# Tidying of the semaphore declarations in norm1, rwkv_prepare and gated_mlp, and of one helper's signature

A Trainium2 kernel in raw Bass, reviewed for correctness before it was run.

## The reference

~~~python
import jax, jax.numpy as jnp
from jax import lax
import numpy as np
D_MODEL = 1024
BATCH = 1
SEQ = 1024
DEPTH = 1
DEC_BATCH = 8
DEC_SEQ = 8
PAST_LEN = 1024
PAGE_SIZE = 128
HEAD_DIM = 64
RWKV_HEADS = 4
RWKV_W = RWKV_HEADS * HEAD_DIM
W_LORA = 32
A_LORA = 32
G_LORA = 64
RWKV_PROJ = 3 * RWKV_W + W_LORA + A_LORA + G_LORA
GN_EPS = 64e-5
GMLP_GROUPS = 4
GMLP_W = GMLP_GROUPS * HEAD_DIM
CHUNK = 128
LN_EPS = 1e-5
SB_HEADS = 8
SB_W = SB_HEADS * HEAD_DIM
Q_BLOCK = 128
SB_BIAS_INIT = -6.0
D_MIX = RWKV_W + GMLP_W + SB_W
P_TOTAL = RWKV_PROJ + 2 * GMLP_W + 3 * SB_W
N_GROUPS = 4
EXPERTS_PER_GROUP = 4
N_EXPERTS = N_GROUPS * EXPERTS_PER_GROUP
TOP_K = 2
D_EXPERT = 256
N_MOD = 6
RMS_EPS = 1e-6
kernel_name = "hymba_rwkv7_gmlp_stickbreak_hmoe_step"
def rms_norm(x, g):
    x32 = x.astype(jnp.float32)
    y = x32 * lax.rsqrt(jnp.mean(x32 * x32, axis=-1, keepdims=True) + RMS_EPS)
    return (y * g.astype(jnp.float32)).astype(x.dtype)
def rwkv_step(S, inp):
    r, dec, k, v, a_vec, b_vec = inp
    Sa = jnp.einsum('bhij,bhj->bhi', S, a_vec)
    S = S * dec[:, :, None, :] + Sa[..., None] * b_vec[:, :, None, :] + v[..., None] * k[:, :, None, :]
    y = jnp.einsum('bhij,bhj->bhi', S, r)
    return S, y
def rwkv_mix(p, p_prev, S0, mu, w0, w_up, a0, a_up, g_up, k_k, k_a, r_k, ln_g, ln_b):
    B, T, _ = p.shape
    f32 = jnp.float32
    prev = jnp.concatenate([p_prev[:, None, :].astype(p.dtype), p[:, :-1]], axis=1)
    ps = p + mu * (prev - p)
    o = 3 * RWKV_W
    r = ps[..., 0:RWKV_W]
    k = ps[..., RWKV_W:2 * RWKV_W]
    v = ps[..., 2 * RWKV_W:o]
    wd = ps[..., o:o + W_LORA]
    ad = ps[..., o + W_LORA:o + W_LORA + A_LORA]
    gd = ps[..., o + W_LORA + A_LORA:]
    w = -jax.nn.softplus(-(w0 + jnp.tanh(wd) @ w_up).astype(f32)) - 0.5
    decay = jnp.exp(-jnp.exp(w))
    a = jax.nn.sigmoid((a0 + ad @ a_up).astype(f32))
    g = jax.nn.sigmoid(gd) @ g_up
    def heads(t):
        return t.astype(f32).reshape(B, T, RWKV_HEADS, HEAD_DIM)
    kk = heads(k * k_k)
    kk = kk * lax.rsqrt(jnp.maximum(jnp.sum(kk * kk, axis=-1, keepdims=True), 1e-24))
    ah = heads(a)
    kh = heads(k) * (1.0 + (ah - 1.0) * k_a.reshape(RWKV_HEADS, HEAD_DIM).astype(f32))
    rh, vh, dh = heads(r), heads(v), heads(decay)
    a_vec = -kk
    b_vec = kk * ah
    xs = tuple(jnp.swapaxes(t, 0, 1) for t in (rh, dh, kh, vh, a_vec, b_vec))
    S, y = lax.scan(rwkv_step, S0.astype(f32), xs)
    y = jnp.swapaxes(y, 0, 1)
    mean = jnp.mean(y, axis=-1, keepdims=True)
    var = jnp.mean(jnp.square(y - mean), axis=-1, keepdims=True)
    y = (y - mean) * lax.rsqrt(var + GN_EPS)
    y = y * ln_g.reshape(RWKV_HEADS, HEAD_DIM).astype(f32) + ln_b.reshape(RWKV_HEADS, HEAD_DIM).astype(f32)
    bonus = jnp.sum(rh * kh * r_k.astype(f32), axis=-1, keepdims=True) * vh
    out = ((y + bonus).reshape(B, T, RWKV_W) * g.astype(f32)).astype(p.dtype)
    return out, S.astype(S0.dtype), p[:, -1]
def gmlp_mix(u, v, ln_g, ln_b, ws, bs):
    B, T, _ = u.shape
    f32 = jnp.float32
    u = jax.nn.gelu(u)
    v = jax.nn.gelu(v).astype(f32).reshape(B, T, GMLP_GROUPS, HEAD_DIM)
    mean = jnp.mean(v, axis=-1, keepdims=True)
    var = jnp.mean(jnp.square(v - mean), axis=-1, keepdims=True)
    v = (v - mean) * lax.rsqrt(var + LN_EPS)
    v = v * ln_g.reshape(GMLP_GROUPS, HEAD_DIM).astype(f32) + ln_b.reshape(GMLP_GROUPS, HEAD_DIM).astype(f32)
    n_chunks = -(-T // CHUNK)
    pad = n_chunks * CHUNK - T
    vp = jnp.pad(v, ((0, 0), (0, pad), (0, 0), (0, 0))).reshape(B, n_chunks, CHUNK, GMLP_GROUPS, HEAD_DIM)
    wm = ws.astype(f32) * jnp.tril(jnp.ones((CHUNK, CHUNK), f32))
    mixed = jnp.einsum('gts,bnsgc->bntgc', wm, vp) + jnp.swapaxes(bs.astype(f32), 0, 1)[None, None, :, :, None]
    mixed = mixed.reshape(B, n_chunks * CHUNK, GMLP_W)[:, :T]
    y = (u.astype(f32) * mixed).astype(u.dtype)
    return y, v.reshape(B, T, GMLP_W).astype(u.dtype)
def sb_block(q, k, v, q_pos, k_pos, bias):
    f32 = jnp.float32
    z = jnp.einsum('bqhd,bkhd->bhqk', q.astype(f32), k.astype(f32)) * (HEAD_DIM ** -0.5)
    z = z + bias.astype(f32)[None, :, None, None]
    mask = k_pos[None, :] < q_pos[:, None]
    log_not = jnp.where(mask, jax.nn.log_sigmoid(-z), 0.0)
    shifted = jnp.concatenate([log_not[..., 1:], jnp.zeros_like(log_not[..., :1])], axis=-1)
    tail = lax.cumsum(shifted, axis=3, reverse=True)
    A = jnp.where(mask, jnp.exp(jax.nn.log_sigmoid(z) + tail), 0.0)
    return jnp.einsum('bhqk,bkhd->bqhd', A, v.astype(f32)).astype(q.dtype)
def sb_sweep(q, k_all, v_all, q_offset, bias):
    Tq = q.shape[1]
    outs = []
    for s0 in range(0, Tq, Q_BLOCK):
        s1 = min(s0 + Q_BLOCK, Tq)
        kend = q_offset + s1
        q_pos = q_offset + jnp.arange(s0, s1)
        k_pos = jnp.arange(kend)
        outs.append(sb_block(q[:, s0:s1], k_all[:, :kend], v_all[:, :kend], q_pos, k_pos, bias))
    return jnp.concatenate(outs, axis=1)
def hier_moe(h, rg_w, rg_b, re_w, re_b, wg, wu, wd):
    f32 = jnp.float32
    N = h.shape[0]
    pg = jax.nn.softmax((h @ rg_w + rg_b).astype(f32), axis=-1)
    pg_top, g_idx = lax.top_k(pg, 1)
    el = (h @ re_w + re_b).astype(f32).reshape(N, N_GROUPS, EXPERTS_PER_GROUP)
    el = jnp.take_along_axis(el, g_idx[:, :, None], axis=1)[:, 0]
    pe = jax.nn.softmax(el, axis=-1)
    pe_top, e_idx = lax.top_k(pe, TOP_K)
    pe_top = pe_top / jnp.sum(pe_top, axis=-1, keepdims=True)
    gate = pg_top * pe_top
    ids = g_idx * EXPERTS_PER_GROUP + e_idx
    dense_w = jnp.sum(jax.nn.one_hot(ids, N_EXPERTS, dtype=f32) * gate[..., None], axis=1)
    hid = jax.nn.silu(jnp.einsum('nd,edf->nef', h, wg)) * jnp.einsum('nd,edf->nef', h, wu)
    hid = hid * dense_w[:, :, None].astype(h.dtype)
    return jnp.einsum('nef,efd->nd', hid, wd)
def trunk_layer(x, c, lw, rwkv_S0, rwkv_shift0, past_k, past_v):
    B, T, _ = x.shape
    mod = (jax.nn.silu(c) @ lw['w_mod'] + lw['b_mod']).reshape(B, N_MOD, 1, D_MODEL)
    shift1, scale1, gate1, shift2, scale2, gate2 = (mod[:, i] for i in range(N_MOD))
    h = rms_norm(x, lw['norm1_g']) * (1.0 + scale1) + shift1
    p = h @ lw['w_in']
    o = RWKV_PROJ
    p_rwkv = p[..., :o]
    g_u = p[..., o:o + GMLP_W]
    g_v = p[..., o + GMLP_W:o + 2 * GMLP_W]
    o = o + 2 * GMLP_W
    q = p[..., o:o + SB_W].reshape(B, T, SB_HEADS, HEAD_DIM)
    k = p[..., o + SB_W:o + 2 * SB_W].reshape(B, T, SB_HEADS, HEAD_DIM)
    v = p[..., o + 2 * SB_W:o + 3 * SB_W].reshape(B, T, SB_HEADS, HEAD_DIM)
    y_rwkv, S_new, shift_new = rwkv_mix(p_rwkv, rwkv_shift0, rwkv_S0, lw['rwkv_mu'], lw['rwkv_w0'], lw['rwkv_w_up'],
                                        lw['rwkv_a0'], lw['rwkv_a_up'], lw['rwkv_g_up'], lw['rwkv_k_k'],
                                        lw['rwkv_k_a'], lw['rwkv_r_k'], lw['rwkv_ln_g'], lw['rwkv_ln_b'])
    y_gmlp, v_rows = gmlp_mix(g_u, g_v, lw['gmlp_ln_g'], lw['gmlp_ln_b'], lw['gmlp_ws'], lw['gmlp_bs'])
    if past_k is None:
        k_all, v_all, q_off = k, v, 0
    else:
        k_all = jnp.concatenate([past_k.astype(k.dtype), k], axis=1)
        v_all = jnp.concatenate([past_v.astype(v.dtype), v], axis=1)
        q_off = past_k.shape[1]
    y_sb = sb_sweep(q, k_all, v_all, q_off, lw['sb_bias']).reshape(B, T, SB_W)
    mixed = jnp.concatenate([y_rwkv, y_gmlp, y_sb], axis=-1) @ lw['w_out']
    x = x + gate1 * mixed
    h2 = rms_norm(x, lw['norm2_g']) * (1.0 + scale2) + shift2
    moe = hier_moe(h2.reshape(B * T, D_MODEL), lw['router_g_w'], lw['router_g_b'], lw['router_e_w'],
                   lw['router_e_b'], lw['exp_wg'], lw['exp_wu'], lw['exp_wd']).reshape(B, T, D_MODEL)
    x = x + gate2 * moe
    return x, S_new, shift_new, k, v, v_rows
def setup_inputs(seed: int = 0) -> dict:
    key = jax.random.key(seed)
    ks = iter(jax.random.split(key, 64))
    f32 = jnp.float32
    def nrm(shape, scale=1.0):
        return scale * jax.random.normal(next(ks), shape, f32)
    n_pages = PAST_LEN // PAGE_SIZE
    n_pool = (DEC_BATCH * n_pages * 5) // 4
    x_prompt = nrm((BATCH, SEQ, D_MODEL))
    x_sample = nrm((DEC_BATCH, DEC_SEQ, D_MODEL))
    cache_k = nrm((DEPTH, n_pool, PAGE_SIZE, SB_HEADS, HEAD_DIM))
    cache_v = nrm((DEPTH, n_pool, PAGE_SIZE, SB_HEADS, HEAD_DIM))
    page_table = jax.random.permutation(next(ks), n_pool)[:DEC_BATCH * n_pages].reshape(DEC_BATCH, n_pages).astype(jnp.int32)
    state_rwkv = nrm((DEPTH, DEC_BATCH, RWKV_HEADS, HEAD_DIM, HEAD_DIM), 0.1)
    state_rwkv_shift = nrm((DEPTH, DEC_BATCH, RWKV_PROJ))
    c_prompt = nrm((BATCH, D_MODEL))
    c_sample = nrm((DEC_BATCH, D_MODEL))
    b_mod = nrm((DEPTH, N_MOD, D_MODEL), 0.02).at[:, 2].add(1.0).at[:, 5].add(1.0).reshape(DEPTH, N_MOD * D_MODEL)
    return {
        'x_prompt': x_prompt,
        'x_sample': x_sample,
        'cache_k': cache_k,
        'cache_v': cache_v,
        'page_table': page_table,
        'state_rwkv': state_rwkv,
        'state_rwkv_shift': state_rwkv_shift,
        'c_prompt': c_prompt,
        'c_sample': c_sample,
        'norm1_g': 1.0 + nrm((DEPTH, D_MODEL), 0.02),
        'norm2_g': 1.0 + nrm((DEPTH, D_MODEL), 0.02),
        'w_mod': nrm((DEPTH, D_MODEL, N_MOD * D_MODEL), 0.1 * D_MODEL ** -0.5),
        'b_mod': b_mod,
        'w_in': nrm((DEPTH, D_MODEL, P_TOTAL), D_MODEL ** -0.5),
        'rwkv_mu': jax.random.uniform(next(ks), (DEPTH, RWKV_PROJ), f32),
        'rwkv_w0': jax.random.uniform(next(ks), (DEPTH, RWKV_W), f32, -6.5, -1.5),
        'rwkv_w_up': nrm((DEPTH, W_LORA, RWKV_W), 0.1),
        'rwkv_a0': nrm((DEPTH, RWKV_W), 0.1),
        'rwkv_a_up': nrm((DEPTH, A_LORA, RWKV_W), 0.1),
        'rwkv_g_up': nrm((DEPTH, G_LORA, RWKV_W), G_LORA ** -0.5),
        'rwkv_k_k': 0.85 + nrm((DEPTH, RWKV_W), 0.02),
        'rwkv_k_a': 1.0 + nrm((DEPTH, RWKV_W), 0.02),
        'rwkv_r_k': nrm((DEPTH, RWKV_HEADS, HEAD_DIM), 0.1),
        'rwkv_ln_g': 1.0 + nrm((DEPTH, RWKV_W), 0.02),
        'rwkv_ln_b': nrm((DEPTH, RWKV_W), 0.01),
        'gmlp_ln_g': 1.0 + nrm((DEPTH, GMLP_W), 0.02),
        'gmlp_ln_b': nrm((DEPTH, GMLP_W), 0.01),
        'gmlp_ws': nrm((DEPTH, GMLP_GROUPS, CHUNK, CHUNK), CHUNK ** -0.5),
        'gmlp_bs': 1.0 + nrm((DEPTH, GMLP_GROUPS, CHUNK), 0.02),
        'sb_bias': SB_BIAS_INIT + nrm((DEPTH, SB_HEADS), 0.3),
        'w_out': nrm((DEPTH, D_MIX, D_MODEL), D_MIX ** -0.5),
        'router_g_w': nrm((DEPTH, D_MODEL, N_GROUPS), D_MODEL ** -0.5),
        'router_g_b': nrm((DEPTH, N_GROUPS), 0.01),
        'router_e_w': nrm((DEPTH, D_MODEL, N_EXPERTS), D_MODEL ** -0.5),
        'router_e_b': nrm((DEPTH, N_EXPERTS), 0.01),
        'exp_wg': nrm((DEPTH, N_EXPERTS, D_MODEL, D_EXPERT), D_MODEL ** -0.5),
        'exp_wu': nrm((DEPTH, N_EXPERTS, D_MODEL, D_EXPERT), D_MODEL ** -0.5),
        'exp_wd': nrm((DEPTH, N_EXPERTS, D_EXPERT, D_MODEL), D_EXPERT ** -0.5),
        'final_g': 1.0 + nrm((D_MODEL,), 0.02),
    }
def reference(x_prompt, x_sample, cache_k, cache_v, page_table, state_rwkv, state_rwkv_shift, c_prompt, c_sample,
              norm1_g, norm2_g, w_mod, b_mod, w_in, rwkv_mu, rwkv_w0, rwkv_w_up, rwkv_a0, rwkv_a_up, rwkv_g_up,
              rwkv_k_k, rwkv_k_a, rwkv_r_k, rwkv_ln_g, rwkv_ln_b, gmlp_ln_g, gmlp_ln_b, gmlp_ws, gmlp_bs, sb_bias,
              w_out, router_g_w, router_g_b, router_e_w, router_e_b, exp_wg, exp_wu, exp_wd, final_g):
    B = x_prompt.shape[0]
    DB = x_sample.shape[0]
    n_pages = page_table.shape[1]
    xp, xs = x_prompt, x_sample
    kp_l, vp_l, ks_l, vs_l = [], [], [], []
    Sp_l, shp_l, Ss_l, shs_l, gv_l = [], [], [], [], []
    for l in range(DEPTH):
        lw = dict(norm1_g=norm1_g[l], norm2_g=norm2_g[l], w_mod=w_mod[l], b_mod=b_mod[l], w_in=w_in[l],
                  rwkv_mu=rwkv_mu[l], rwkv_w0=rwkv_w0[l], rwkv_w_up=rwkv_w_up[l], rwkv_a0=rwkv_a0[l],
                  rwkv_a_up=rwkv_a_up[l], rwkv_g_up=rwkv_g_up[l], rwkv_k_k=rwkv_k_k[l], rwkv_k_a=rwkv_k_a[l],
                  rwkv_r_k=rwkv_r_k[l], rwkv_ln_g=rwkv_ln_g[l], rwkv_ln_b=rwkv_ln_b[l], gmlp_ln_g=gmlp_ln_g[l],
                  gmlp_ln_b=gmlp_ln_b[l], gmlp_ws=gmlp_ws[l], gmlp_bs=gmlp_bs[l], sb_bias=sb_bias[l],
                  w_out=w_out[l], router_g_w=router_g_w[l], router_g_b=router_g_b[l], router_e_w=router_e_w[l],
                  router_e_b=router_e_b[l], exp_wg=exp_wg[l], exp_wu=exp_wu[l], exp_wd=exp_wd[l])
        S0 = jnp.zeros((B, RWKV_HEADS, HEAD_DIM, HEAD_DIM), xp.dtype)
        sh0 = jnp.zeros((B, RWKV_PROJ), xp.dtype)
        xp, Sp, shp, kp, vp, _ = trunk_layer(xp, c_prompt, lw, S0, sh0, None, None)
        past_k = cache_k[l][page_table].reshape(DB, n_pages * PAGE_SIZE, SB_HEADS, HEAD_DIM)
        past_v = cache_v[l][page_table].reshape(DB, n_pages * PAGE_SIZE, SB_HEADS, HEAD_DIM)
        xs, Ss, shs, ksm, vsm, gv = trunk_layer(xs, c_sample, lw, state_rwkv[l], state_rwkv_shift[l], past_k, past_v)
        kp_l.append(kp); vp_l.append(vp); ks_l.append(ksm); vs_l.append(vsm)
        Sp_l.append(Sp); shp_l.append(shp); Ss_l.append(Ss); shs_l.append(shs); gv_l.append(gv)
    y_prompt = rms_norm(xp, final_g)
    y_sample = rms_norm(xs, final_g)
    return (y_prompt, y_sample, jnp.stack(kp_l), jnp.stack(vp_l), jnp.stack(ks_l), jnp.stack(vs_l),
            jnp.stack(Sp_l), jnp.stack(shp_l), jnp.stack(Ss_l), jnp.stack(shs_l), jnp.stack(gv_l))
_drawn_inputs = setup_inputs
def setup_inputs(seed=0):
    import zlib
    import numpy as np
    out = dict(_drawn_inputs(seed))
    spreads = {}
    factors = {'rwkv_k_a': 2.732,
     'rwkv_ln_g': 13.311,
     'rwkv_ln_b': 28.096,
     'gmlp_ln_g': 9.445,
     'gmlp_ln_b': 18.769,
     'gmlp_bs': 15.047,
     'router_g_b': 29.675,
     'router_e_b': 18.908,
     'final_g': 23.597,
     'norm2_g': 4.328,
     'sb_bias': 30.856,
     'cache_k': 8.0,
     'cache_v': 8.0}
    for name, (base, spread) in spreads.items():
        noise = np.random.default_rng([zlib.crc32(name.encode()), seed]).standard_normal(out[name].shape)
        drawn = base * np.exp(spread * noise) if base else spread * noise
        out[name] = __import__('jax').numpy.asarray(drawn.astype(out[name].dtype))
    for name, factor in factors.items():
        out[name] = (out[name] * factor).astype(out[name].dtype)
    return out
~~~

## The kernel before

This version passed the check below.

Parts that the change does not touch are left out, as marked.

~~~python
from contextlib import ExitStack
import numpy as np
import concourse.bass as bass
from concourse import mybir
F32 = mybir.dt.float32
I32 = mybir.dt.int32
U32 = mybir.dt.uint32
ALU = mybir.AluOpType
ACT = mybir.ActivationFunctionType
AXX = mybir.AxisListType.X
P = 128
D = 1024
KT = D // P
SEQ, SB, ST = 1024, 8, 8
NS = SB * ST
TOK = SEQ + NS
NT = SEQ // P
COLS = ((0, 512), (512, 1024), (1024, TOK))
HD = 64
RW, RH = 256, 4
RPROJ = 896
RF = RPROJ // P
GW, GG = 256, 4
SBW, SH = 512, 8
OG = RPROJ
OQ = OG + 2 * GW
PAGE, NPAGE = 128, 8
NE, DE, NGR = 16, 256, 4
ET = (2 * TOK + NE * (P - 1)) // P
C = 64
NC = SEQ // C
RMS_EPS, GN_EPS, LN_EPS = 1e-6, 64e-5, 1e-5
DECAY = float(np.exp(-0.5))
# ... lines 34 to 62 left out
class Phase:
# ... lines 64 to 73 left out
    def sb(self, name, shape, dt=F32):
        return self.ctx.enter_context(self.nc.sbuf_tensor(f"{self.name}_{name}", shape, dt))
    def ps(self, name, shape, dt=F32):
        return self.ctx.enter_context(self.nc.psum_tensor(f"{self.name}_{name}", shape, dt))
    def sem(self, name):
        self.semaphores.append(self.nc.alloc_semaphore(name=f"{self.name}_{name}"))
# ... lines 80 to 103 left out
MOD_COLS = 512
MOD_LATE = range(3 * D // MOD_COLS, 6 * D // MOD_COLS)
def early_places(keep):
    return keep["mT"][:, :, 0:GW + SBW], keep["R"][:, 2:4, 0:D]
def modulation(nc, T, keep, mod_rows):
    W, NM, WC = 3, 3 * D, MOD_COLS
    R = SB + 1
# ... lines 111 to 168 left out
                dve.sem_inc(row_done, W)
                dve.wait_ge(c_turned, 1)
                nc.vector.tensor_copy(c_T[:, :, :], ps_T[:, :, :]).then_inc(cT_ready, 1)
                dve.wait_ge(b_loaded, 16)
                def add_bias(n, u, r):
                    dve.wait_ge(prod_done, W + n + 1)
                    nc.vector.tensor_tensor(rows[:, bass.ds(n * WC, WC)], ps[0:R, u, :],
                                            bias[:, bass.ds(n * WC, WC)], ALU.add).then_inc(row_done, 1)
                each(dve, NM // WC, add_bias, W)
def rows_of(n):
    return NS if isinstance(n, int) and n == NT else P
def load_mod(eng, dst, mod_rows, what, loaded):
    eng.dma_start(dst[:, :], mod_rows[SB:SB + 1, what * D:(what + 1) * D].to_broadcast([P, D])).then_inc(loaded, 16)
def load_mod_sampled(eng, dst, mod_rows, what, loaded):
    for b in range(SB):
        eng.dma_start(dst[b * ST:(b + 1) * ST, :],
                      mod_rows[b:b + 1, what * D:(what + 1) * D].to_broadcast([ST, D])).then_inc(loaded, 16)
def norm1(nc, T, keep, mod_rows):
    hT, v_sb, v_g = keep["hT"], keep["v_sb"], keep["v_g"]
    w_view = T["w_in"].rearrange("(k p) n -> p k n", p=P)
    x_tiles = T["x_prompt"].rearrange("(n p) d -> n p d", p=P)
    with Phase(nc, "n1") as ph:
        wv, x = early_places(keep)
        wv_loaded, x_loaded = keep["wv_loaded"], keep["x_loaded"]
        h = ph.sb("h", [P, 2, D])
        squares = ph.sb("squares", [P, 2, D])
        ht = ph.sb("ht", [P, 2, KT, P])
        gain = {"p": ph.sb("gain_p", [P, D]), "s": ph.sb("gain_s", [NS, D])}
        shift = {"p": ph.sb("shift_p", [P, D]), "s": ph.sb("shift_s", [NS, D])}
        g = ph.sb("g", [P, D])
        ss, ms, rt, rstd = (ph.sb(x_, [P, 2]) for x_ in ("ss", "ms", "rt", "rstd"))
        ps_h = ph.ps("ps_h", [P, 2, KT, P])
        ps_v = ph.ps("ps_v", [P, 2, 1024])
        (mod_loaded, x_free, sq_done, ms_done, rt_done, rstd_done, scaled, h_done, turned, ht_ready,
         copied, v_done, v_kept, gains, mod_s_loaded) = (ph.sem(x_) for x_ in (
             "mod_loaded", "x_free", "sq_done", "ms_done", "rt_done", "rstd_done", "scaled", "h_done",
             "turned", "ht_ready", "copied", "v_done", "v_kept", "gains", "mod_s_loaded"))
        with nc.Block() as block:
            @block.sync
            def _(sp):
                sp.dma_start(g[:, :], T["norm1_g"].to_broadcast([P, D])).then_inc(mod_loaded, 16)
                load_mod(sp, gain["p"], mod_rows, 1, mod_loaded)
                load_mod(sp, shift["p"], mod_rows, 0, mod_loaded)
                def load(n, u, r):
                    sp.wait_ge(x_free, n + 1)
                    src = T["x_sample"] if rows_of(n) == NS else x_tiles[bass.ds(n, 1), :, :].squeeze(0)
                    sp.dma_start(x[0:rows_of(n), u, :], src).then_inc(x_loaded[u], 16)
                with sp.Fori(1, NT // 2) as i:
                    for u in range(2):
                        load(i * 2 + u, u, i)
                load(NT, 0, NT // 2)
                for x_ in range(2):
                    sp.dma_start(keep["R"][:, x_, 0:KT // 2 * GW].rearrange("p (k c) -> p k c", c=GW),
                                 w_view[:, x_ * KT // 2:(x_ + 1) * KT // 2, OG:OG + GW]).then_inc(keep["w_u_loaded"], 16)
                sp.wait_ge(v_kept, 2 * (NT + 1) + 4)
                sp.dma_start(T["v_prompt"].rearrange("(n p) c -> p n c", p=P), v_sb[:, 0:NT, :]).then_inc(keep["v_stored"], 16)
                sp.dma_start(T["v_sample"], v_sb[0:NS, NT, :]).then_inc(keep["v_stored"], 16)
            @block.scalar
            def _(act):
                act.sem_inc(ht_ready, 2)
                def stats(n, u, r):
                    m = rows_of(n)
                    act.wait_ge(x_loaded[u], r * 16 + 16)
                    nc.scalar.activation(squares[0:m, u, :], x[0:m, u, :], ACT.Square,
                                         accum_out=ss[0:m, u:u + 1]).then_inc(sq_done, 1)
                    act.wait_ge(ms_done, n + 1)
                    nc.scalar.activation(rt[0:m, u:u + 1], ms[0:m, u:u + 1], ACT.Sqrt).then_inc(rt_done, 1)
                def evacuate(n, u, r):
                    m = rows_of(n)
                    act.wait_ge(turned, n + 3)
                    act.wait_ge(copied, n + 1)
                    act.wait_ge(v_done, n + 1)
                    nc.scalar.activation(ht[:, u, :, 0:m], ps_h[:, u, :, 0:m], ACT.Copy).then_inc(ht_ready, 1)
                ahead(act, NT + 1, stats, evacuate)
            @block.gpsimd
            def _(pool):
# ... lines 245 to 247 left out
                def copy(n, u, r):
                    m = rows_of(n)
                    pool.wait_ge(ht_ready, n + 3)
                    nc.gpsimd.tensor_copy(hT[:, :, bass.ds(n * P, m)], ht[:, u, :, 0:m]).then_inc(copied, 1)
                each(pool, NT + 1, copy)
            @block.vector
            def _(dve):
                dve.sem_inc(x_free, 2)
                dve.sem_inc(v_kept, 4)
                dve.wait_ge(mod_loaded, 16 * 3)
                nc.vector.scalar_tensor_tensor(gain["p"][:, :], gain["p"][:, :], 1.0, g[:, :],
                                               ALU.add, ALU.mult).then_inc(gains, 1)
                dve.wait_ge(gains, 1)
                def norm(n, u, r):
                    m = rows_of(n)
                    group = "s" if m == NS else "p"
                    if group == "s":
# ... lines 265 to 267 left out
                        dve.wait_ge(gains, 2)
                    dve.wait_ge(sq_done, n + 1)
                    nc.vector.tensor_scalar(ms[0:m, u:u + 1], ss[0:m, u:u + 1], 1.0 / D, RMS_EPS,
                                            ALU.mult, ALU.add).then_inc(ms_done, 1)
                    dve.wait_ge(rt_done, n + 1)
                    nc.vector.reciprocal(rstd[0:m, u:u + 1], rt[0:m, u:u + 1]).then_inc(rstd_done, 1)
                    dve.wait_ge(rstd_done, n + 1)
                    dve.wait_ge(turned, n + 1)
                    nc.vector.scalar_tensor_tensor(h[0:m, u, :], x[0:m, u, :], rstd[0:m, u:u + 1], gain[group][0:m, :],
                                                   ALU.mult, ALU.mult).then_inc(x_free, 1)
                    dve.wait_ge(x_free, n + 3)
                    nc.vector.tensor_tensor(h[0:m, u, :], h[0:m, u, :], shift[group][0:m, :],
                                            ALU.add).then_inc(h_done, 1)
                def keep_v(n, u, r):
                    m = rows_of(n)
# ... lines 283 to 288 left out
            def _(pe):
                pe.sem_inc(turned, 2)
                pe.sem_inc(v_done, 2)
                def turn(n, u, r):
                    m = rows_of(n)
                    pe.wait_ge(h_done, n + 1)
                    pe.wait_ge(ht_ready, n + 1)
                    for k in range(KT):
                        last = nc.tensor.transpose(ps_h[:, u, k, 0:m], h[0:m, u, k * P:(k + 1) * P],
                                                   keep["ident"][0:m, 0:m])
                    last.then_inc(turned, 1)
                def project(n, u, r):
                    m = rows_of(n)
                    pe.wait_ge(wv_loaded, 32)
                    pe.wait_ge(ht_ready, n + 3)
                    pe.wait_ge(v_kept, 2 * n + 2)
                    for col, lo, hi in ((0, 0, GW), (512, GW, GW + SBW)):
# ... lines 306 to 310 left out
BUILT = 2 * (2 * 4 + 1 + 4 + 1 + 4)
NORM_STEPS = 9
STAGED = 10
LN_STEPS = 20
CLIP = 20.0
STEPS = 21
def rwkv_project(nc, T, keep):
    hT, R = keep["hT"], keep["R"]
    w_view = T["w_in"].rearrange("(k p) n -> p k n", p=P)
    with Phase(nc, "rp") as ph:
# ... lines 321 to 333 left out
        with nc.Block() as block:
# ... lines 335 to 369 left out
            def _(act):
                act.sem_inc(p_kept, 2)
                act.wait_ge(carried_turned, 1)
                nc.scalar.activation(carried_T[:, :, :], ps_c[:, :, :], ACT.Copy).then_inc(carried_kept, 1)
                act.wait_ge(zeroed, 1)
                def evacuate(n, u, r):
                    act.wait_ge(projected, n + 3)
# ... lines 377 to 392 left out
            def _(dve):
                dve.sem_inc(mixed, 2)
                nc.vector.memset(p_at[:, :, 0:1], 0.0).then_inc(zeroed, 1)
                dve.wait_ge(carried_kept, 1)
                def mix(n, u, r):
# ... lines 398 to 419 left out
        rows = slice(h * HD, h * HD + HD)
        for m in masks.values():
            step(nc.gpsimd.memset(m[rows, :, :], 1.0))
            select(m[rows, 0, :], ALU.is_gt, 0, [[-1, C]], 1)
            select(m[rows, 1, :], ALU.is_gt, 0, [[1, C]], -1)
            select(m[rows, 2, :], ALU.is_ge, 0, [[1, C]], -1)
        step(nc.gpsimd.memset(own[rows, :], 1.0))
        for ap, pattern in ((masks["s"][rows, :, :], [[0, 3], [-ST, SB], [0, ST]]), (own[rows, :], [[-ST, SB]])):
            select(ap, ALU.is_ge, 0, pattern, 1)
            select(ap, ALU.is_ge, ST - 1, [[-x_, n_] for x_, n_ in pattern], -1)
        step(nc.gpsimd.tensor_copy(I2[rows, :], ident[rows, rows]))
        for x_ in "ps":
            step(nc.gpsimd.memset(blocks[x_][rows, :, :, :], 0.0))
            step(nc.gpsimd.tensor_copy(blocks[x_][rows, :, h, :], masks[x_][rows, 0:2, :]))
    assert count[0] == BUILT
def rwkv_prepare(nc, T, keep, mod_rows):
    c_T = keep["c_T"]
    MR = SB + 1
    w_view = T["w_mod"].rearrange("(k p) n -> p k n", p=P)
    mod_cols = lambda i: slice(MOD_LATE[i] * MOD_COLS, (MOD_LATE[i] + 1) * MOD_COLS)
    R, B, ends, head_ones, gates, bonus = (keep[x_] for x_ in ("R", "B", "ends", "head_ones", "rwkv_g", "bonus"))
    with Phase(nc, "rq") as ph:
        t_w, t_a, t_l, t_k, t_e, t_x, t_y = (ph.sb(x_, [P, TOK])[:, :] for x_ in ("t_w", "t_a", "t_l", "t_k", "t_e", "t_x", "t_y"))
        inside = ph.sb("inside", [P, TOK])
        up = ph.sb("up", [P, RW])
        gd = ph.sb("gd", [P, TOK])
        cols = {x_: ph.sb(x_, [P, 2]) for x_ in ("w0", "a0", "k_k", "k_a", "r_k", "k_0")}
        w_mod, b_mod = ph.sb("w_mod", [P, 2, KT, MOD_COLS]), ph.sb("b_mod", [MR, 2, MOD_COLS])
        mod_sum = ph.sb("mod_sum", [MR, 2, MOD_COLS])
        ps_mod = ph.ps("ps_mod", [P, 2, MOD_COLS])
        masks_built, mod_done, mod_kept, mod_added = (ph.sem(x_) for x_ in ("masks_built", "mod_done", "mod_kept", "mod_added"))
        mod_loaded, mod_stored = ([ph.sem(f"{x_}{u}") for u in range(2)] for x_ in ("mod_loaded", "mod_stored"))
        ps_w, ps_a = ph.ps("ps_w", [P, 1536]), ph.ps("ps_a", [P, 1536])
        (loaded, masked, lora_in, w_up, a_up, g_up, w_sig, a_sig, g_kept, squared, sums, did) = (ph.sem(x_) for x_ in (
            "loaded", "masked", "lora_in", "w_up", "a_up", "g_up", "w_sig", "a_sig", "g_kept", "squared", "sums", "did"))
        rooted, exp_l, exp_nl, exp_p, ranked, bonus_sum, const = (ph.sem(x_) for x_ in (
            "rooted", "exp_l", "exp_nl", "exp_p", "ranked", "bonus_sum", "const"))
        with nc.Block() as block:
            @block.sync
            def _(sp):
                with nc.allow_non_contiguous_dma(reason="one scalar per feature"):
                    for x_, name in (("w0", "rwkv_w0"), ("a0", "rwkv_a0"), ("k_k", "rwkv_k_k"), ("k_a", "rwkv_k_a"),
                                     ("r_k", "rwkv_r_k")):
                        sp.dma_start(cols[x_][:, :], T[name].rearrange("a (f p) -> p (a f)", p=P)).then_inc(loaded, 16)
                sp.dma_start(up[0:32, :], T["rwkv_w_up"]).then_inc(loaded, 16)
                sp.dma_start(up[32:64, :], T["rwkv_a_up"]).then_inc(loaded, 16)
                sp.dma_start(up[64:P, :], T["rwkv_g_up"]).then_inc(loaded, 16)
                def store(i):
                    sp.wait_ge(mod_added, i + 1)
                    sp.dma_start(mod_rows[:, mod_cols(i)], mod_sum[:, i % 2, :]).then_inc(mod_stored[i % 2], 16)
                for i in range(len(MOD_LATE)):
                    if i >= 2:
                        sp.wait_ge(mod_done, i - 1)
                        store(i - 2)
                    sp.dma_start(w_mod[:, i % 2, :, :], w_view[:, :, mod_cols(i)]).then_inc(mod_loaded[i % 2], 16)
                    sp.dma_start(b_mod[:, i % 2, :], T["b_mod"][:, mod_cols(i)].to_broadcast([MR, MOD_COLS])
                                 ).then_inc(mod_loaded[i % 2], 16)
                for i in range(len(MOD_LATE) - 2, len(MOD_LATE)):
                    store(i)
                for u in range(2):
                    sp.wait_ge(mod_stored[u], len(MOD_LATE) // 2 * 16)
            @block.gpsimd
            def _(pool):
                chunk_masks(nc, pool, keep, masks_built)
                for i in range(len(MOD_LATE)):
                    pool.wait_ge(mod_kept, i + 1)
                    nc.gpsimd.tensor_tensor(mod_sum[:, i % 2, :], mod_sum[:, i % 2, :], b_mod[:, i % 2, :], ALU.add).then_inc(mod_added, 1)
            @block.tensor
            def _(pe):
                def up_project(ps, rows, f, done):
# ... lines 490 to 493 left out
                def modulate(i):
                    pe.wait_ge(mod_loaded[i % 2], i // 2 * 32 + 32)
                    if i >= 2:
                        pe.wait_ge(mod_kept, i - 1)
# ... lines 498 to 501 left out
                def head_sum(ps, of, done):
                    for lo, hi in COLS:
                        last = nc.tensor.matmul(ps[:, lo:hi], head_ones[:, :], of[:, lo:hi], start=True, stop=True)
                    last.then_inc(done, 1)
                pe.wait_ge(loaded, 16 * 8)
                pe.wait_ge(lora_in, 3)
                for f in range(2):
                    if f:
                        pe.wait_ge(did, STEPS)
                        pe.wait_ge(g_kept, 1)
                    up_project(ps_w, slice(0, 32), f, w_up)
                    up_project(ps_a, slice(32, 64), f, a_up)
                    modulate(3 * f)
                    pe.wait_ge(w_sig, f + 1)
                    pe.wait_ge(squared, f + 1)
                    head_sum(ps_w, t_k, sums)
                    pe.wait_ge(did, f * STEPS + 4)
                    pe.wait_ge(rooted, f + 1)
                    up_project(ps_w, slice(64, P), f, g_up)
                    modulate(3 * f + 1)
                    modulate(3 * f + 2)
                    pe.wait_ge(a_sig, f + 1)
                    pe.wait_ge(did, f * STEPS + 12)
                    head_sum(ps_a, t_x, bonus_sum)
            @block.scalar
            def _(act):
                act.wait_ge(loaded, 16 * 8)
                nc.scalar.activation(gd[0:32, :], R[0:32, 6, :], ACT.Tanh).then_inc(lora_in, 1)
                nc.scalar.activation(gd[64:P, :], R[64:P, 6, :], ACT.Sigmoid).then_inc(lora_in, 1)
                nc.scalar.activation(gd[32:64, :], R[32:64, 6, :], ACT.Copy).then_inc(lora_in, 1)
                def keep_modulation(i):
                    act.wait_ge(mod_done, i + 1)
# ... lines 534 to 536 left out
                for f in range(2):
                    if f:
                        act.wait_ge(did, STEPS)
                    act.wait_ge(w_up, f + 1)
                    nc.scalar.activation(t_w, ps_w[:, 0:TOK], ACT.Sigmoid, bias=cols["w0"][:, f:f + 1]).then_inc(w_sig, 1)
                    act.wait_ge(a_up, f + 1)
                    nc.scalar.activation(t_a, ps_a[:, 0:TOK], ACT.Sigmoid, bias=cols["a0"][:, f:f + 1]).then_inc(a_sig, 1)
                    nc.scalar.activation(t_k, R[:, 2 + f, :], ACT.Square, scale=cols["k_k"][:, f:f + 1]).then_inc(squared, 1)
                    keep_modulation(3 * f)
                    act.wait_ge(did, f * STEPS + 4)
                    nc.scalar.activation(t_k, t_y, ACT.Sqrt).then_inc(rooted, 1)
                    act.wait_ge(did, f * STEPS + 6)
                    nc.scalar.activation(t_e, t_e, ACT.Exp, scale=-DECAY).then_inc(exp_p, 1)
                    nc.scalar.activation(t_w, t_l, ACT.Exp, scale=DECAY).then_inc(exp_nl, 1)
                    act.wait_ge(exp_nl, f + 1)
                    nc.scalar.activation(t_l, t_l, ACT.Exp, scale=-DECAY).then_inc(exp_l, 1)
                    act.wait_ge(g_up, f + 1)
                    nc.scalar.activation(gates[:, f, :], ps_w[:, 0:TOK], ACT.Copy).then_inc(g_kept, 1)
                    keep_modulation(3 * f + 1)
                    keep_modulation(3 * f + 2)
            @block.vector
            def _(dve):
# ... lines 559 to 565 left out
                count = [0]
                nc.vector.memset(inside[:, :], 1.0).then_inc(const, 1)
                dve.wait_ge(const, 1)
                nc.vector.memset(inside[:, 0:SEQ:C], 0.0).then_inc(const, 1)
                nc.vector.memset(inside[:, SEQ::ST], 0.0).then_inc(const, 1)
                dve.wait_ge(loaded, 16 * 8)
                nc.vector.tensor_scalar(cols["k_0"][:, :], cols["k_a"][:, :], -1.0, 1.0, ALU.mult, ALU.add).then_inc(const, 1)
                dve.wait_ge(const, 4)
                for f in range(2):
                    r, k, v = R[:, f, :], R[:, 2 + f, :], R[:, 4 + f, :]
                    sc = {x_: c[:, f:f + 1] for x_, c in cols.items()}
                    if f:
                        dve.wait_ge(bonus_sum, 1)
                        dve.wait_ge(exp_l, 1)
                    dve.wait_ge(w_sig, f + 1)
                    step(nc.vector.tensor_tensor_scan(t_l, inside[:, :], t_w, 0.0, ALU.mult, ALU.add))
                    step(nc.vector.tensor_scalar(t_x, k, sc["k_k"], None, ALU.mult))
                    step(nc.vector.tensor_tensor(t_e, t_l, t_w, ALU.subtract))
                    dve.wait_ge(sums, f + 1)
                    step(nc.vector.tensor_scalar(t_y, ps_w[:, 0:TOK], 1e-24, None, ALU.max))
                    dve.wait_ge(rooted, f + 1)
                    step(nc.vector.reciprocal(t_y, t_k))
                    step(nc.vector.tensor_tensor(t_x, t_x, t_y, ALU.mult))
# ... lines 589 to 611 left out
def rwkv_chunks(nc, T, keep):
# ... lines 613 to 615 left out
    LEVELS = 5
    TURNS = NT
    HALF = [slice(0, HD), slice(HD, P)]
    L_, N_ = 0, 1
    with Phase(nc, "rc") as ph:
# ... lines 621 to 623 left out
        RING = 3
        pw = ph.sb("pw", [P, RING, 2, 4, P])
        inv = ph.sb("inv", [P, 4, P])
        M = ph.sb("M", [P, 2, 4, C])
        LkT = ph.sb("LkT", [P, 4, P])
        tok = ph.sb("tok", [P, 4, 4, P])
        X, W = ph.sb("X", [P, 4, P]), ph.sb("W", [P, 4, P])
        U, U_s = ph.sb("U", [P, 2, P]), ph.sb("U_s", [P, 2, C])
        S = ph.sb("S", [P, 2, 2, P])
# ... lines 633 to 658 left out
        with nc.Block() as block:
# ... lines 660 to 708 left out
            def _(pe):
# ... lines 710 to 725 left out
                def before_state(n, u, chunks, before):
                    Q = [(2 * ch + f, ch, f) for ch in range(chunks) for f in range(2)]
                    b_and_I = lambda ch, f: mv[:, u, ch, 4 + f:7:2 - f, :]
                    r_and_a = lambda ch, f: mv[:, u, ch, f:f + 3:2, :]
                    I = lambda ch: mv[:, u, ch, 6, :]
# ... lines 731 to 753 left out
                    def square(k):
                        L, N = pw[:, (k - 1) % RING, L_, :, :], pw[:, (k - 1) % RING, N_, :, :]
# ... lines 756 to 912 left out
            def _(dve):
                def norm_steps(n):
# ... lines 915 to 923 left out
                    def mean_square():
                        dve.wait_ge(g["sums"], n + 1)
                        step(2, nc.vector.tensor_scalar(r, half(1), 1.0 / HD, GN_EPS, ALU.mult, ALU.add))
                    def invert(f):
                        dve.wait_ge(g["rooted"], n + 1)
                        step(3 + f, nc.vector.reciprocal(root[:, f, 0:m], root[:, f, 0:m]))
                    def affine():
# ... lines 931 to 969 left out
                def prompt(n, u, r, before):
                    keep_turn(n, u, 4, masks["p"], blocks["p"], before)
                    for c in range(2):
                        dve.wait_ge(g["u_done"], 2 * n + c + 1)
                        nc.vector.tensor_copy(U[:, :, :], bd(3, 2)).then_inc(g["u_kept"], 1)
                        dve.wait_ge(g["y_done"], 2 * n + c + 1 + 4)
                        for f in range(2):
# ... lines 977 to 979 left out
                        last.then_inc(g["s_kept"], 1)
                nc.vector.memset(tok[:, :, :, :], 0.0).then_inc(g["zeroed"], 1)
                nc.vector.memset(S[:, 0, :, :], 0.0).then_inc(g["s_kept"], 1)
                dve.wait_ge(g["ln_loaded"], 32)
                turns(dve, prompt)
                keep_turn(TURNS, 0, 2, masks["s"], blocks["s"], True)
                dve.wait_ge(g["u_done"], 2 * TURNS + 1)
                for f in range(2):
                    nc.vector.tensor_tensor(UVm[:, f, :, :], bank[3 + f][:, :].rearrange("p (b i) -> p b i", b=SB),
# ... lines 989 to 992 left out
                dve.wait_ge(g["parts"], 4)
                nc.vector.tensor_tensor(U_s[:, :, :], U_s[:, :, :], q4(7)[:, 0:2, :], ALU.add).then_inc(g["u_kept"], 1)
                dve.wait_ge(g["u_kept"], 2 * TURNS + 1)
                for f in range(2):
                    if f:
                        dve.wait_ge(g["s_done"], 1)
                    for rows, x_, src in ((slice(0, P), 0, U_s[:, f, :]), *((rows, 1, tok[rows, 3, f, rows]) for rows in HALF)):
                        nc.vector.tensor_tensor(UVm[rows, x_, :, :], bc(src, 1, SB), bc(own[rows, :], 2, C), ALU.mult).then_inc(g["masked_uv"], 1)
                dve.wait_ge(g["y_done"], 2 * TURNS + 2 + 4)
                dve.wait_ge(g["s_done"], 2)
                for f in range(2):
                    nc.vector.tensor_tensor(Ss[:, f, :, :], Ss[:, f, :, :], bc(ends[:, f, NC:], 2, HD), ALU.mult).then_inc(g["parts"], 1)
                dve.wait_ge(g["parts"], 6)
                for f in range(2):
                    nc.vector.tensor_tensor(Ss[:, f, :, :], Ss[:, f, :, :], bank[f][:, :].rearrange("p (b i) -> p b i", b=SB),
                                            ALU.add).then_inc(g["s_kept"], 1)
                for step_of_norm in norm_steps(TURNS):
                    step_of_norm()
def gated_mlp(nc, T, keep):
    hT, mT, v_g, ident = keep["hT"], keep["mT"], keep["v_g"], keep["ident"]
    G = GG * NT
    parts = [(slice(0, P), slice(0, NT), G, 0), (slice(0, NS), slice(NT, NT + 1), GG, 1)]
    with Phase(nc, "gm") as ph:
        w_u = lambda k, f: keep["R"][:, k // (KT // 2), k % (KT // 2) * GW + f * P:k % (KT // 2) * GW + (f + 1) * P]
        ws, wsT = ph.sb("ws", [P, GG, P]), ph.sb("wsT", [P, GG, P])
        ws_s, ws_sT = ph.sb("ws_s", [NS, GG, NS]), ph.sb("ws_sT", [NS, GG, NS])
        bs, bs_s = ph.sb("bs", [P, 2, P]), ph.sb("bs_s", [P, 2, ST])
        g, b = ph.sb("g", [P, GW]), ph.sb("b", [P, GW])
        sq = ph.sb("sq", [P, NT + 1, GW])
        st = [ph.sb(f"st{x_}", [P, 2, G]) for x_ in range(3)]
        mixed = ph.sb("mixed", [P, 2, TOK])
        ps_u, ps_m, ps_s = ph.ps("ps_u", [P, 1536]), ph.ps("ps_m", [P, 2, SEQ]), ph.ps("ps_s", [P, 512])
        ps_u1 = ps_m[:, :, :].rearrange("p f t -> p (f t)")
        (loaded, zeroed, masked, u_done, u_kept, gelus, squared, rooted, turned, turned_kept, did, mixes,
         stored) = (ph.sem(x_) for x_ in (
             "loaded", "zeroed", "masked", "u_done", "u_kept", "gelus", "squared", "rooted", "turned",
             "turned_kept", "did", "mixes", "stored"))
        def groups(t, part, size=None):
            rows, tiles, n, _ = part
            return t[rows, tiles, :].rearrange("p t (g c) -> p (t g) c", c=HD)
        with nc.Block() as block:
            @block.sync
            def _(sp):
                sp.dma_start(ws[:, :, :], T["gmlp_ws"].rearrange("g t s -> t g s")).then_inc(loaded, 16)
                sp.dma_start(g[:, :], T["gmlp_ln_g"].to_broadcast([P, GW])).then_inc(loaded, 16)
                sp.dma_start(b[:, :], T["gmlp_ln_b"].to_broadcast([P, GW])).then_inc(loaded, 16)
                for x_ in range(GG):
                    rows = slice(x_ % 2 * HD, x_ % 2 * HD + HD)
                    sp.dma_start(bs[rows, x_ // 2, :], T["gmlp_bs"][x_:x_ + 1, :].to_broadcast([HD, P])).then_inc(loaded, 16)
                    sp.dma_start(bs_s[rows, x_ // 2, :], T["gmlp_bs"][x_:x_ + 1, 0:ST].to_broadcast([HD, ST])).then_inc(loaded, 16)
                sp.wait_ge(zeroed, 1)
                for x_ in range(SB):
                    at = slice(x_ * ST, x_ * ST + ST)
                    sp.dma_start(ws_s[at, :, at], T["gmlp_ws"][:, 0:ST, 0:ST].rearrange("g t s -> t g s")).then_inc(loaded, 16)
                sp.wait_ge(did, LN_STEPS)
                sp.dma_start(T["g_v_sample"], v_g[0:NS, NT, :]).then_inc(stored, 16)
                sp.wait_ge(stored, 16)
            @block.gpsimd
            def _(pool):
                nc.gpsimd.memset(ws_s[:, :, :], 0.0).then_inc(zeroed, 1)
                pool.wait_ge(loaded, 16 * (3 + 2 * GG + SB))
                nc.gpsimd.affine_select(out=ws[:, :, :], in_=ws[:, :, :], compare_op=ALU.is_ge, fill=0.0, base=0,
                                        pattern=[[0, GG], [-1, P]], channel_multiplier=1).then_inc(masked, 1)
                nc.gpsimd.affine_select(out=ws_s[:, :, :], in_=ws_s[:, :, :], compare_op=ALU.is_ge, fill=0.0, base=0,
                                        pattern=[[0, GG], [-1, NS]], channel_multiplier=1).then_inc(masked, 1)
            @block.tensor
            def _(pe):
                pe.wait_ge(keep["w_u_loaded"], 32)
                for f, ps in enumerate((ps_u, ps_u1)):
                    for lo, hi in COLS:
                        for k in range(KT):
                            last = nc.tensor.matmul(ps[:, lo:hi], w_u(k, f), hT[:, k, lo:hi],
                                                    start=(k == 0), stop=(k == KT - 1))
                    last.then_inc(u_done, 1)
                pe.wait_ge(masked, 2)
                pe.wait_ge(u_kept, 1)
                for x_ in range(GG):
                    nc.tensor.transpose(ps_s[:, x_ * P:(x_ + 1) * P], ws[:, x_, :], ident[:, :])
                    last = nc.tensor.transpose(ps_u[0:NS, x_ * NS:(x_ + 1) * NS], ws_s[:, x_, :], ident[0:NS, 0:NS])
                last.then_inc(turned, 1)
                pe.wait_ge(turned_kept, 2)
                pe.wait_ge(u_kept, 2)
                pe.wait_ge(did, LN_STEPS)
                at = lambda x_: (slice(x_ % 2 * HD, x_ % 2 * HD + HD), slice(x_ * HD, x_ * HD + HD))
# ... lines 1077 to 1080 left out
                for x_ in range(GG):
# ... lines 1082 to 1085 left out
                    if x_ % 2:
                        last.then_inc(mixes, 1)
            @block.scalar
            def _(act):
                for rows, tiles, _, _ in parts:
                    nc.scalar.activation(v_g[rows, tiles, :], v_g[rows, tiles, :], ACT.Gelu_apprx_tanh).then_inc(gelus, 1)
                for i, (rows, _, n, _) in enumerate(parts):
                    act.wait_ge(did, LN_STEPS // 2 * i + 6)
                    nc.scalar.activation(st[2][rows, i, 0:n], st[1][rows, i, 0:n], ACT.Sqrt).then_inc(rooted, 1)
                for f, ps in enumerate((ps_u, ps_u1)):
                    act.wait_ge(u_done, f + 1)
                    nc.scalar.activation(mT[:, 2 + f, :], ps[:, 0:TOK], ACT.Gelu_apprx_tanh).then_inc(u_kept, 1)
                act.wait_ge(turned, 1)
                nc.scalar.activation(wsT[:, :, :].rearrange("p g t -> p (g t)"), ps_s[:, :], ACT.Copy).then_inc(turned_kept, 1)
                nc.scalar.activation(ws_sT[:, :, :].rearrange("p g t -> p (g t)"), ps_u[0:NS, 0:GG * NS],
                                     ACT.Copy).then_inc(turned_kept, 1)
            @block.vector
            def _(dve):
# ... lines 1104 to 1108 left out
                for i, part in enumerate(parts):
# ... lines 1110 to 1112 left out
                    m_tiles = NT if i == 0 else 1
                    dve.wait_ge(gelus, i + 1)
                    step(nc.vector.tensor_reduce(mean, v, axis=AXX, op=ALU.add))
                    step(nc.vector.tensor_scalar(mean, mean, 1.0 / HD, None, ALU.mult))
# ... lines 1117 to 1119 left out
                    step(nc.vector.tensor_scalar(ms, ms, 1.0 / HD, LN_EPS, ALU.mult, ALU.add))
                    dve.wait_ge(rooted, i + 1)
                    step(nc.vector.reciprocal(rt, rt))
                    step(nc.vector.tensor_tensor(v, v, bc(rt, 2, HD), ALU.mult))
                    t = v_g[rows, tiles, :]
                    dve.wait_ge(loaded, 16 * (3 + 2 * GG + SB))
                    step(nc.vector.tensor_tensor(t, t, bc(g[rows, :], 1, m_tiles), ALU.mult))
                    step(nc.vector.tensor_tensor(t, t, bc(b[rows, :], 1, m_tiles), ALU.add))
                assert count[0] == LN_STEPS
                dve.wait_ge(u_kept, 2)
                for f in range(2):
                    dve.wait_ge(mixes, f + 1)
                    step(nc.vector.tensor_tensor(mixed[:, f, 0:SEQ].rearrange("p (n t) -> p n t", n=NT),
                                                 ps_m[:, f, :].rearrange("p (n t) -> p n t", n=NT), bc(bs[:, f, :], 1, NT), ALU.add))
# ... lines 1134 to 1137 left out
def attention(nc, T, keep):
# ... lines 1139 to 1141 left out
    WT, TT = 512, 512 // P
# ... lines 1143 to 1148 left out
    NB, NR = len(blocks), 4
    BANKS, BUF = 4, 3
# ... lines 1151 to 1360 left out
def sampled_attention(nc, T, keep):
    mT, v_new, qs, ks = keep["mT"], keep["v_new"], keep["qs"], keep["ks"]
    ident, neg_from, neg_ones = keep["ident"], keep["neg_from"], keep["neg_ones"]
    FT, HC = SBW // P, SH * ST
    TWO = 2 * ST
    HALF = NPAGE // 2
# ... lines 1367 to 1651 left out
def out_project(nc, T, keep, mod_rows, h2_rows):
    mT, x1, logits, ident = keep["mT"], keep["x1"], keep["logits"], keep["ident"]
    NL = NGR + NE
# ... lines 1655 to 1807 left out
def route(nc, T, keep, slot_token, tile_expert):
    logits, slots, gates, neg_ones = keep["logits"], keep["slots"], keep["gates"], keep["neg_ones"]
    N, EG = NT + 1, NE // NGR
    MAX_TILES = -(-TOK // P)
    with Phase(nc, "rt") as ph:
# ... lines 1813 to 1834 left out
        PICKED, PLACED, EXPERT = 34, 68, 75
        with nc.Block() as block:
# ... lines 1837 to 1878 left out
            def _(dve):
# ... lines 1880 to 1884 left out
                V = nc.vector
# ... lines 1886 to 1947 left out
def experts(nc, T, keep, h2_rows, slot_token, tile_expert, slot_rows):
    ident = keep["ident"]
    FK, HALF = DE // P, ET // 2
# ... lines 1951 to 2280 left out
INPUTS = ['x_prompt', 'x_sample', 'cache_k', 'cache_v', 'page_table', 'state_rwkv', 'state_rwkv_shift', 'c_prompt',
# ... lines 2282 to 2285 left out
SHAPES = {'x_prompt': (SEQ, D), 'x_sample': (NS, D), 'cache_k': (80, PAGE, SBW), 'cache_v': (80, PAGE, SBW),
# ... lines 2287 to 2291 left out
OUTPUTS = [('y_prompt', (SEQ, D), (1, SEQ, D)), ('y_sample', (NS, D), (SB, ST, D)),
# ... lines 2293 to 2297 left out
def program(nc, inputs):
    arrays, T = {}, {}
    for name in INPUTS:
# ... lines 2301 to 2303 left out
        T[name] = nc.dram_tensor(f"in_{name}", a.shape, mybir.dt.from_np(a.dtype), kind="ExternalInput").ap()
    for name, shape, _ in OUTPUTS:
        T[name] = nc.dram_tensor(f"out_{name}", shape, F32, kind="ExternalOutput").ap()
    def scratch(name, shape, dt=F32):
        return nc.dram_tensor(name, tuple(shape), dt, kind="Internal").ap()
# ... lines 2309 to 2318 left out
~~~

## The change

The edit trims declarations that no instruction uses any longer. The semaphores `scaled` (norm1), `masked` and `ranked` (rwkv_prepare) and `squared` (gated_mlp) leave both the unpacking tuples and the name lists, and the helper `groups` loses its `size=None` parameter. The instruction streams, buffers and waits are meant to stay as they were, with four fewer semaphores allocated.

~~~diff
--- before.py
+++ after.py
@@ -198,11 +198,11 @@
         g = ph.sb("g", [P, D])
         ss, ms, rt, rstd = (ph.sb(x_, [P, 2]) for x_ in ("ss", "ms", "rt", "rstd"))
         ps_h = ph.ps("ps_h", [P, 2, KT, P])
         ps_v = ph.ps("ps_v", [P, 2, 1024])
-        (mod_loaded, x_free, sq_done, ms_done, rt_done, rstd_done, scaled, h_done, turned, ht_ready,
+        (mod_loaded, x_free, sq_done, ms_done, rt_done, rstd_done, h_done, turned, ht_ready,
          copied, v_done, v_kept, gains, mod_s_loaded) = (ph.sem(x_) for x_ in (
-             "mod_loaded", "x_free", "sq_done", "ms_done", "rt_done", "rstd_done", "scaled", "h_done",
+             "mod_loaded", "x_free", "sq_done", "ms_done", "rt_done", "rstd_done", "h_done",
              "turned", "ht_ready", "copied", "v_done", "v_kept", "gains", "mod_s_loaded"))
         with nc.Block() as block:
             @block.sync
             def _(sp):
@@ -449,12 +449,12 @@
         ps_mod = ph.ps("ps_mod", [P, 2, MOD_COLS])
         masks_built, mod_done, mod_kept, mod_added = (ph.sem(x_) for x_ in ("masks_built", "mod_done", "mod_kept", "mod_added"))
         mod_loaded, mod_stored = ([ph.sem(f"{x_}{u}") for u in range(2)] for x_ in ("mod_loaded", "mod_stored"))
         ps_w, ps_a = ph.ps("ps_w", [P, 1536]), ph.ps("ps_a", [P, 1536])
-        (loaded, masked, lora_in, w_up, a_up, g_up, w_sig, a_sig, g_kept, squared, sums, did) = (ph.sem(x_) for x_ in (
-            "loaded", "masked", "lora_in", "w_up", "a_up", "g_up", "w_sig", "a_sig", "g_kept", "squared", "sums", "did"))
-        rooted, exp_l, exp_nl, exp_p, ranked, bonus_sum, const = (ph.sem(x_) for x_ in (
-            "rooted", "exp_l", "exp_nl", "exp_p", "ranked", "bonus_sum", "const"))
+        (loaded, lora_in, w_up, a_up, g_up, w_sig, a_sig, g_kept, squared, sums, did) = (ph.sem(x_) for x_ in (
+            "loaded", "lora_in", "w_up", "a_up", "g_up", "w_sig", "a_sig", "g_kept", "squared", "sums", "did"))
+        rooted, exp_l, exp_nl, exp_p, bonus_sum, const = (ph.sem(x_) for x_ in (
+            "rooted", "exp_l", "exp_nl", "exp_p", "bonus_sum", "const"))
         with nc.Block() as block:
             @block.sync
             def _(sp):
                 with nc.allow_non_contiguous_dma(reason="one scalar per feature"):
@@ -1022,13 +1022,13 @@
         st = [ph.sb(f"st{x_}", [P, 2, G]) for x_ in range(3)]
         mixed = ph.sb("mixed", [P, 2, TOK])
         ps_u, ps_m, ps_s = ph.ps("ps_u", [P, 1536]), ph.ps("ps_m", [P, 2, SEQ]), ph.ps("ps_s", [P, 512])
         ps_u1 = ps_m[:, :, :].rearrange("p f t -> p (f t)")
-        (loaded, zeroed, masked, u_done, u_kept, gelus, squared, rooted, turned, turned_kept, did, mixes,
+        (loaded, zeroed, masked, u_done, u_kept, gelus, rooted, turned, turned_kept, did, mixes,
          stored) = (ph.sem(x_) for x_ in (
-             "loaded", "zeroed", "masked", "u_done", "u_kept", "gelus", "squared", "rooted", "turned",
+             "loaded", "zeroed", "masked", "u_done", "u_kept", "gelus", "rooted", "turned",
              "turned_kept", "did", "mixes", "stored"))
-        def groups(t, part, size=None):
+        def groups(t, part):
             rows, tiles, n, _ = part
             return t[rows, tiles, :].rearrange("p t (g c) -> p (t g) c", c=HD)
         with nc.Block() as block:
             @block.sync
~~~

## The check

The check is the build for the chip, then a run in the instruction-level simulator with its race detector on. The run must end, and the outputs must be finite and agree with the reference within bounds. The ways it can end:

A. it passes
B. a data race: two accesses to the same memory (SBUF, PSUM or DRAM) that nothing orders, a PSUM bank conflict among them
C. a semaphore race: a wait that different increments can meet, or an increment or clear that is not ordered with a wait and can change what the wait sees
D. deadlock or hang: instructions wait on each other for ever, whether the build finds the cycle, the simulator stops, or the run times out
E. NaN or inf turns up in an output or on the way
F. wrong values: finite, but they differ from the reference by more than the check allows
G. a read of memory that was never written or still holds another tile's data, or an access out of bounds
H. the build refuses the kernel: no space, an operand or instruction that the hardware rules do not allow, or a check of the builder such as low-precision accumulation
I. the chip stops the program with an error

## The review, before the run

The edit changes no engine instruction, address, wait value or increment. It could fail in four ways: a tuple that no longer lines up with its strings, a removed name still used, a caller still passing `size`, or a side effect of allocating fewer semaphores.

**Tuple alignment.** A target paired with the wrong string would only mislabel a semaphore. A wrong length would stop the build.
- norm1 has 14 targets and 14 strings, in the same order from `mod_loaded` to `mod_s_loaded`.
- rwkv_prepare's first group has 11 and 11, from `loaded` to `did`. Its second has 6 and 6: `rooted, exp_l, exp_nl, exp_p, bonus_sum, const`.
- gated_mlp has 12 and 12, from `loaded` to `stored`.

**`scaled` in norm1.** Between the two vector instructions on `h`, the order comes from `x_free`. It starts at 2, the `scalar_tensor_tensor` adds 1, and `dve.wait_ge(x_free, n + 3)` follows. That is the job `scaled` would have had. The sync, scalar and tensor code shown never names it. The short gaps sit at the start of the pool block, in the sampled-gain branch, in `keep_v` and in the end of `project`. The sampled branch is followed by `dve.wait_ge(gains, 2)`, so it uses `gains`. `v_kept` reaches 4 + 2·9 = 22, which matches `2 * (NT + 1) + 4`.

**`masked` and `ranked` in rwkv_prepare.** The gpsimd block is shown whole; it uses `masks_built`, `mod_kept` and `mod_added`. ScalarE's shown increments are `lora_in`, `w_sig`, `a_sig`, `squared`, `rooted`, `exp_p`, `exp_nl`, `exp_l` and `g_kept`, and its gap is inside `keep_modulation`. TensorE's gaps are inside `up_project` and `modulate`. That leaves VectorE, whose shown work in the loop goes through `step(...)` and `did`. The other engines wait on `did` at 4, 6, 12 and `STEPS` = 21, never on `ranked`. `squared` stays here, as it must: ScalarE increments it and TensorE waits `squared, f + 1`.

**`squared` in gated_mlp.** ScalarE is shown whole and increments only `gelus`, `rooted`, `u_kept` and `turned_kept`. VectorE needs 10 steps per part (`LN_STEPS` = 20). Steps 1, 2, 6, 7, 8, 9 and 10 are visible, and the three hidden lines before `ms` hold steps 3 to 5. ScalarE's wait at `LN_STEPS // 2 * i + 6` agrees with that. No line is left there for a `squared` wait. `masked` stays here: two `affine_select` increments against `pe.wait_ge(masked, 2)`.

**`groups`.** The body reads `rows, tiles, n, _ = part` and never reads `size`, so the result is the same. A hidden caller with a third argument would raise a TypeError, but the shape comes wholly from `part`, which gives a caller no reason to pass one.

**Allocation.** `Phase.sem` appends each allocated semaphore to a list, so the phase's own list simply becomes shorter. Numbers may shift, but every use goes through the Python handle. Shifted reuse would matter only if an increment were still in flight at a phase's end. rwkv_prepare waits each `mod_stored[u]` to 3·16 = 48. gated_mlp waits `stored` to 16 and `loaded` to 16·19. norm1 sends its late transfers to semaphores in `keep`.

**Unchanged, so as safe as before.** PSUM banks (`ps_u1` aliasing `ps_m` included), SBUF tiles, accumulation flags, dtypes and numerics are all untouched. No wait was removed, so no ordering edge the race detector relied on is gone.

**Least trust.** The hidden vector lines of rwkv_prepare, before `count = [0]` and after step 6, are the only sizeable stretch where `masked` or `ranked` could still appear. A leftover there would be a NameError at build. No visible engine could be the other party to such a semaphore, since no shown line of another engine names one.

Chances: A 95%, B 0.5%, C 0.7%, D 0.5%, E 0.2%, F 0.4%, G 0.2%, H 2.3%, I 0.2%.

Forecast: A

## The result

The version passed the check.

## Which parts matter

Each of these was run through the same check:

- the change without its part at lines 202 to 204 (from `(mod_loaded, x_free, sq_done, ms_done, rt_done, rstd_done, scaled, h_d`) of the kernel before: passed the check
- the change without its part at lines 453 to 456 (from `(loaded, masked, lora_in, w_up, a_up, g_up, w_sig, a_sig, g_kept, squa`) of the kernel before: passed the check
- the change without its part at lines 1026 to 1030 (from `(loaded, zeroed, masked, u_done, u_kept, gelus, squared, rooted, turne`) of the kernel before: passed the check

## Why

The change passes because it removes only four semaphore declarations that nothing uses and one parameter that the helper never reads. It edits no line that issues an instruction, a wait or an increment. The kernel before passed, and its ordering carries over unless a removed name was live, a tuple went out of step, or a shift in semaphore numbers mattered.

**The tuples stay paired.** In `norm1` there are 14 targets and 14 strings. In `rwkv_prepare` the two groups have 11 and 11, then 6 and 6. In `gated_mlp` there are 12 and 12. Dropping a target while leaving its string would give one value too many to unpack and stop the build. Dropping different entries on the two sides, with equal counts, would only change labels: each target would still hold its own semaphore.

**`masked` and `squared` each exist in two of the edited phases, dead in one and live in the other.** This is the riskiest point of the edit.
- `rwkv_prepare` loses `masked`. `gated_mlp` keeps it, where the two `affine_select` instructions increment it and `pe.wait_ge(masked, 2)` holds the transposes of `ws` and `ws_s` until both are masked.
- `gated_mlp` loses `squared`. `rwkv_prepare` keeps it, where the `ACT.Square` into `t_k` increments it and `pe.wait_ge(squared, f + 1)` holds `head_sum(ps_w, t_k, sums)`.

Had the two been exchanged, those lines would have named undefined variables and the build would have failed. Had the waits gone too, TensorE could have read `t_k`, or `ws`, while another engine was still writing it. Neither variant was run.

**`scaled` in `norm1` had no work left to do.** The two VectorE instructions on `h` form a same-engine read after write. The Trainium skill's page "VectorE: DVE Perf Modes" says such a pair is not safe by program order alone. Here `x_free` orders them. It starts at 2, the first instruction carries `.then_inc(x_free, 1)`, and `dve.wait_ge(x_free, n + 3)` stands before the second. For n = 0 the wait needs 3, which is 2 + 1. The same count also frees the `x` buffer for `sp.wait_ge(x_free, n + 1)`.

**`ranked` in `rwkv_prepare` likewise.** VectorE's progress is counted by `did`, on which the other engines wait at 4, 6 and 12 within each pass of `f`, and at `STEPS`. The shown VectorE waits on other engines in the loop use `w_sig`, `rooted`, `sums`, `exp_l` and `bonus_sum`, all kept.

**`groups`.** Its body reads only `rows, tiles, n, _ = part`. The result does not depend on `size`, so only a caller passing a third argument could have broken.

**What the runs decide.** The whole change builds and passes, so no builder line that runs needs a removed name or passes `size`. Three further runs, each leaving one of the three parts out, also pass. No part therefore needs any particular one of the others to hold; no part was run alone.

**What they do not settle.** The runs do not show whether the allocator gives later semaphores other numbers, or whether four fewer allocations matter anywhere outside this check. The kernel before already built within the limit. They also do not show why the four semaphores were ever declared.

## On a chip

The instructions and waits in the code shown are unchanged, so apart from semaphore numbering the change adds no timing question that can be read from that code. If semaphore numbers shift between phases, whether a late increment could land on a reused one on a chip is open; nothing shown settles it, and no chip run is shown.

## The review in hindsight

The forecast was right. What decided it was tracing each removed name to its own phase instead of treating names as global. The review noted that "`squared` stays here, as it must: ScalarE increments it and TensorE waits `squared, f + 1`", and that `masked` stays in `gated_mlp` for "two `affine_select` increments against `pe.wait_ge(masked, 2)`". With the tuple counts (14, 11, 6, 12), that covers the main ways this edit could fail in the code shown.

It also named what carries the order in place of `scaled`, with numbers: `x_free` starts at 2 and the wait needs `n + 3`. The remaining doubt, a leftover use of `masked` or `ranked` on VectorE, was placed correctly as a build failure and given a small share. The passing build closes it.

## What to carry to other kernels

When unused semaphores are removed, check each name inside its own phase, because the same name can be dead in one phase and carry an order in another. Count targets against strings in every unpacking tuple, and look for the semaphore that really orders the pair the removed one seems to describe. If no instruction, wait or increment changes, a leftover use of a removed name should show when the kernel is built, provided that line runs and no outer scope defines the same name. A passing build does not show that shifted semaphore numbers are reused safely; check separately that no increment to a phase's own semaphores is still in flight when the phase ends.
